# A change to a kernel

A Trainium2 kernel in raw Bass. Each change is traced through the code before it is run; then its result is given, and at the end why.

## The inputs

From the reference program:

~~~python
D_MODEL = 1024
BATCH = 1
SEQ = 256
DEPTH = 1
CHUNK = 64
N_MEM = 256
EPS = 1e-6
SB_HEADS = 8
SB_HEAD_DIM = 64
SB_WIDTH = SB_HEADS * SB_HEAD_DIM
SB_Q_BLOCK = 128
GDN_HEADS = 4
GDN_HEAD_DIM = 128
GDN_WIDTH = GDN_HEADS * GDN_HEAD_DIM
CONV_WIDTH = 4
X_HEADS = 4
X_HEAD_DIM = D_MODEL // X_HEADS
PEER_HEADS = 8
PEER_KEYS = 128
PEER_EXPERTS = PEER_KEYS * PEER_KEYS
PEER_TOPK = 16
PEER_QDIM = 256
PEER_TOKEN_BLOCK = 128
IN_SPLIT_SIZES = (SB_WIDTH, SB_WIDTH, SB_WIDTH, GDN_WIDTH, GDN_WIDTH, GDN_WIDTH, GDN_WIDTH,
                  GDN_HEADS, GDN_HEADS, D_MODEL, D_MODEL)
IN_COLS = 3 * SB_WIDTH + 4 * GDN_WIDTH + 2 * GDN_HEADS + 2 * D_MODEL
GLA_HEADS = 4
GLA_DK = 128
GLA_DV = 128
GLA_LOWRANK = 16
GLA_TAU = 16.0
GLA_QK = GLA_HEADS * GLA_DK
GLA_V = GLA_HEADS * GLA_DV
SGU_GROUPS = 4
SGU_GROUP_DIM = 128
SGU_BLOCK = 128
SGU_W = SGU_GROUPS * SGU_GROUP_DIM
PEER_DKEY = 256
PEER_NKEYS = 128
PEER_EXPERTS_2 = PEER_NKEYS * PEER_NKEYS
def setup_inputs(seed=0):
    out = dict(first_inputs(seed))
    for name, value in second_inputs(seed + 1).items():
        if name != "x":
            out[name + "_2"] = value
    return out
def setup_inputs(seed=0):
    import zlib
    import numpy as np
    out = dict(_drawn_inputs(seed))
    spreads = {}
    factors = {'g_cross': 3.327,
     'g_mem': 2.79,
     'gla_norm_g_2': 67.424,
     'sgu_ln_g_2': 154.462,
     'sgu_ln_b_2': 156.218,
     'sgu_b_2': 74.261,
     'g_peer': 3.065,
     'norm2_g_2': 21.175}
    for name, (base, spread) in spreads.items():
        noise = np.random.default_rng([zlib.crc32(name.encode()), seed]).standard_normal(out[name].shape)
        drawn = base * np.exp(spread * noise) if base else spread * noise
        out[name] = __import__('jax').numpy.asarray(drawn.astype(out[name].dtype))
    for name, factor in factors.items():
        out[name] = (out[name] * factor).astype(out[name].dtype)
    return out
~~~

## The kernel

This version passes the check below. Parts that the changes do not touch are left out, as marked.

~~~python
from contextlib import ExitStack
import concourse.bass as bass
from concourse import mybir
ALU = mybir.AluOpType
ACT = mybir.ActivationFunctionType
AX = mybir.AxisListType
F32 = mybir.dt.float32
F32R = mybir.dt.float32r
I32 = mybir.dt.int32
U32 = mybir.dt.uint32
P = 128
S = 256
NT = S // P
D = 1024
KD = D // P
BANK = 512
# ... lines 17 to 25 left out
TAPS = 4
XH, XD = 4, 256
NM = 256
PH, TOPK, NK = 8, 16, 128
LOWRANK = 16
GLA_TAU = 16.0
RAW, SPLIT, PARTS = 4, 2, 2
UNIT_COLS = 2 * P
UNIT = KD * UNIT_COLS
# ... lines 35 to 46 stand in the diff
        self.sem, self.base, self.n = sem, 0, 0
    def up(self, by=1):
        self.n += by
        return by
    def at(self, k):
        return self.base + k
# ... lines 53 to 60 stand in the diff
    def named(self, name):
# ... lines 62 to 71 stand in the diff
    def load_gains(self, sp):
        while self.gains_loaded < min(len(self.gains), self.gains_used + GAIN_SLOTS):
            k = self.gains_loaded
            sig = self.named(f"gain_in{k % GAIN_SLOTS}")
            sp.dma_start(self.gain[:, k % GAIN_SLOTS, :],
                         self.gains[k].partition_broadcast(P)).then_inc(sig.sem, sig.up(16))
            self.gains_loaded += 1
# ... lines 79 to 115 stand in the diff
        return t[:, m % SPLIT, b * n:(b + 1) * n]
    def raw_part(self, m, b):
        n = self.units[m][1] * self.units[m][2] // PARTS
        return self.raw(m)[:, b * n:(b + 1) * n]
    def high(self, act, upto):
# ... lines 121 to 130 stand in the diff
                                      ACT.Copy).then_inc(self.named("weights_high").sem, 1)
            self.high_parts += 1
    def low(self, v, upto):
        while self.low_parts < upto:
            m, b = divmod(self.low_parts, PARTS)
            v.wait_ge(self.named("weights_high").sem, self.low_parts + 1)
            self.nc.vector.tensor_tensor(self.part(self.w_lo, m, b), self.raw_part(m, b), self.part(self.w_hi, m, b).bitcast(F32),
                                         ALU.subtract).then_inc(self.named("weights_low").sem, 1)
            self.low_parts += 1
    def split_weights(self, m):
        kt, cols = self.units[m][1:]
        return tuple(t[:, m % SPLIT, 0:kt * cols].rearrange("p (k n) -> p k n", k=kt) for t in (self.w_hi, self.w_lo))
class Filler:
    def __init__(self, K, src, units, dsts):
        self.K, self.src, self.units, self.dsts = K, src, units, dsts
        self.out = K.named("filled")
        self.out_base, self.chunk, self.evacuations = self.out.n, 0, 0
        done = K.named("projected")
# ... lines 149 to 151 left out
        K = self.K
        ps, mm = K.ps, K.nc.tensor.matmul
        done = K.named("projected")
# ... lines 155 to 161 left out
                pe.wait_ge(K.named("weights_low").sem, PARTS * m + quarter // 2 + 1)
# ... lines 163 to 171 left out
        act.wait_ge(self.K.named("projected").sem, self.K.used_at[self.units[u]])
# ... lines 173 to 175 left out
def stage_setup(K, A):
    nc = K.nc
# ... lines 178 to 185 stand in the diff
            sp.dma_start(K.X[:, :, :], A["x"].rearrange("(t p) d -> p t d", p=P)).then_inc(x_in.sem, x_in.up(16))
# ... lines 187 to 251 left out
        def _(v):
# ... lines 253 to 256 left out
            for b in range(2):
                r = slice(b * CH, (b + 1) * CH)
                for dst, src in ((K.id64, K.ident), (K.up64, K.upper), (K.low64, K.lower)):
                    nc.vector.tensor_copy(dst[r, :], src[r, r]).then_inc(blocks.sem, blocks.up())
                nc.vector.tensor_copy(K.level64[r, :, :], K.level[r, :, r]).then_inc(blocks.sem, blocks.up())
            v.wait_ge(params_out.sem, params_out.at(2))
            nc.vector.memset(K.sgu_wT[CH:P, :, 0:CH], 0.0).then_inc(params_out.sem, params_out.up())
# ... lines 264 to 270 stand in the diff
def stage_norm(K, items, sp_extra=None):
    nc = K.nc
    ps = K.ps
    sq_act, sq_vec, std, inv = K.named("mean_square_act"), K.named("mean_square_vec"), K.named("std"), K.named("inv_std")
    normed, t_ps = K.named("normed"), K.named("transposed_psum")
    t_act, t_vec = K.named("transposed_act"), K.named("transposed_vec")
# ... lines 277 to 341 left out
def cols_jobs(K, units, src, dst, op, engine, arg=None, scale=1.0):
    out, c = [], 0
    for n in units:
        cols = K.units[n][2]
# ... lines 346 to 354 left out
def rows_jobs(K, units, src, dst, op, engine, scale=1.0):
    out, c = [], 0
    for n in units:
        cols = K.units[n][2]
# ... lines 359 to 361 left out
def stage_project(K, jobs, splits=(), split_waits={}, conv=None, norm_next=False, sigmoid=None):
    nc = K.nc
    ps = K.ps
    done, e_act, e_vec, step, wlo, s_hi, s_lo, padded, taps, silu, gate = (K.named(n) for n in (
        "projected", "evacuated_act", "evacuated_vec", "evacuation_step", "weights_low",
        "operand_high", "operand_low", "conv_padded", "conv_taps", "conv_silu", "gate_sigmoid"))
# ... lines 368 to 379 left out
    first = [j for j in range(len(jobs)) if j == 0 or jobs[j][1] != jobs[j - 1][1]]
# ... lines 381 to 387 stand in the diff
            K.load_gains(sp)
            K.reload(sp, prefetch)
# ... lines 390 to 491 left out
def stage_stick_breaking(K, qT, kT, v_rows, o_pair, fill):
    nc = K.nc
    ps = K.ps
    G = 4
    NG = SB_HEADS // G
# ... lines 497 to 503 stand in the diff
        aw = lg
# ... lines 505 to 625 left out
def stage_delta_rule(K, cv, gzT, ba, o_pair, fill, gate, x_rows):
    nc = K.nc
    ps = K.ps
    sg = K.named
    NB = NT * GH
    with ExitStack() as ctx, nc.Block() as block:
        def sb(name, shape, dt=F32):
            return K.sb("gd_" + name, shape, dt, ctx)
# ... lines 634 to 640 left out
        last = fill.units[-1]
# ... lines 642 to 646 left out
        X_, XT, ZT = (sb(n, [P, NT, GH, CH]) for n in ("X", "XT", "ZT"))
# ... lines 648 to 652 left out
        states, scaled = kr, vb[:, 0, :, :]
# ... lines 654 to 666 stand in the diff
            "gd_rhs", "gd_beta_decayed", "gd_solved_psum", "gd_w_psum", "gd_solved", "gd_w", "gd_q_decayed"))
# ... lines 668 to 674 stand in the diff
# ... lines 675 to 1057 left out
def stage_cross_attention(K, qT, kT, v_rows, o_pair):
    nc = K.nc
    ps = K.ps
    sg = K.named
# ... lines 1062 to 1068 stand in the diff
        m_ = K.sb("x_m", [P, NT, XH], ctx=ctx)
# ... lines 1070 to 1117 left out
        def _(act):
# ... lines 1119 to 1124 left out
            for c in range(KD // 2):
                act.wait_ge(o_ps.sem, o_ps.at(c + 1))
                nc.scalar.activation(o_pair[0][:, 2 * c:2 * c + 2, :], ps[:, c, :].rearrange("p (c s) -> p c s", s=S),
                                     ACT.Copy).then_inc(o_out.sem, o_out.up())
    K.end_stage()
def stage_gla_sgu(K, qT, kr, vr, rT, alT, suT, sv, ya_pair, yb_pair, fill):
    nc = K.nc
    ps = K.ps
# ... lines 1133 to 1141 stand in the diff
        zl, lg, ek = (sb(n, [P, NT, GW]) for n in ("z", "lg", "ek"))
        kd = lg
        dc = sb("dc", [P, NT, GH, 2])
        St = sb("S", [P, NCH, GH, P])
# ... lines 1146 to 1262 left out
        def _(act):
# ... lines 1264 to 1297 left out
            for n, (y, pair) in enumerate(((ybT, yb_pair), (yaT, ya_pair))):
                act.wait_ge(y_made.sem, y_made.at(1 + n))
                ac.activation(pair[0][:, :, :], y[:, :, :], ACT.Copy).then_inc(y_high.sem, y_high.up())
            fill.evacuate(act, ACT.Sigmoid)
# ... lines 1302 to 1308 stand in the diff
    HEADS = NT * PH
    ROWS = HEADS * TOPK
    PER_T = PH * TOPK
    FIRST_LAST = ROWS - TOPK
# ... lines 1313 to 1331 stand in the diff
        scores = sb("scores", [P, NT, 2 * PH * NK])
        idx = sb("idx", [P, NT, PH * TOPK], I32)
# ... lines 1334 to 1338 left out
        eq = sb("eq", [P, 2, TOPK, TOPK])
        sel = sb("sel", [P, 2, TOPK])
# ... lines 1341 to 1349 stand in the diff
        hidden, active, weight = (sb(n, [P, 2, TOPK]) for n in ("hidden", "active", "weight"))
        c1 = cand[:, :, :].rearrange("p a b -> p (a b)")
        c2 = cand2[:, :, :].rearrange("p a b -> p (a b)")
# ... lines 1353 to 1373 stand in the diff
        def _(v):
            ve = nc.vector
            def top_k(g, part):
                T, h = divmod(g, PH)
                hs = scores[:, T, h * 2 * NK:(h + 1) * 2 * NK].rearrange("p (a n) -> p a n", a=2)
                def after(n):
# ... lines 1380 to 1386 stand in the diff
                    ve.max(tv[:, 1, 0:8], hs[:, 1, :]).then_inc(tk.sem, 1)
                    after(1)
# ... lines 1389 to 1459 left out
            v.wait_ge(std.sem, std.at(1))
            ve.reciprocal(iv[:, :], sd[:, :]).then_inc(inv.sem, inv.up())
            v.wait_ge(sg(f"gain_in{gain_slot}").sem, 16 * gain_load)
            v.wait_ge(inv.sem, inv.at(1))
# ... lines 1464 to 1481 stand in the diff
                    v.wait_ge(u_in[i % RING].sem, u_in[i % RING].at(16 * (i // RING + 1)))
                    if i >= 2:
# ... lines 1484 to 1499 stand in the diff
                j = FIRST_LAST + s
# ... lines 1501 to 1523 stand in the diff
                nc.scalar.activation(gate[:, g % 2, :], shifted[:, g % SHIFTS, :], ACT.Exp,
                                     accum_out=gsum[:, g % 2:g % 2 + 1]).then_inc(g_exp.sem, 1)
                nc.scalar.activation(K.unread[:, :], K.ones[:, 0:1], gelu).then_inc(ready.sem, 1)
            def tokens_out(T):
                nc.scalar.activation(tokens(T), K.XN[:, T, :], ACT.Copy).then_inc(x_ps.sem, 1)
            nc.scalar.activation(K.XN[:, 0, :], K.X[:, 0, :], ACT.Square, scale=float(D) ** -0.5,
                                 accum_out=ss[:, 0:1]).then_inc(sq_act.sem, sq_act.up())
# ... lines 1531 to 1565 stand in the diff
                act.wait_ge(wts.sem, wts.at(g + 1))
                for s in range(TOPK):
# ... lines 1568 to 1571 left out
                    if n >= DIAGS:
                        act.wait_ge(pe_used.sem, pe_used.at(n - DIAGS + 1))
                    nc.scalar.activation(diag[:, n % DIAGS, :], K.ident[:, :], ACT.Copy,
# ... lines 1575 to 1588 stand in the diff
            def gather_u(i):
# ... lines 1590 to 1643 stand in the diff
            for n in range(nkeys):
                last = nc.tensor.transpose(ps[:, 4 + n // 4, (n % 4) * P:(n % 4 + 1) * P], sk[:, n, :], K.ident[:, :])
            last.then_inc(sk_ps.sem, sk_ps.up())
            for j in range(2 * NT):
                T, half = divmod(j, 2)
                pe.wait_ge(normed.sem, normed.at(T + 1))
                for k in range(4):
# ... lines 1651 to 1686 stand in the diff
    nc = K.nc
# ... lines 1688 to 1694 left out
def program(nc, A, out):
    with ExitStack() as root:
        K = Core(nc, root)
# ... lines 1698 to 1706 stand in the diff
        K.in_chunk = sb("in_chunk", [P, 2, P])
        K.id64, K.up64, K.low64 = (sb(name, [P, CH]) for name in ("id64", "up64", "low64"))
        K.level64 = sb("level64", [P, len(LEVELS), CH])
        K.eps, K.unread = sb("eps", [P, 1]), sb("unread", [P, 1])
        K.iota16i, K.iota16 = sb("iota16i", [P, TOPK], I32), sb("iota16", [P, TOPK])
        K.NPROW = TAPS * 3 * GH + 1 + GH
        K.prow, K.pcol = sb("prow", [64, P]), sb("pcol", [P, 64])
        K.gdn_gain = K.pcol[:, TAPS * 3 * GH:TAPS * 3 * GH + 1]
        K.gla_gain = K.pcol[:, TAPS * 3 * GH + 1:K.NPROW]
        K.wgu = sb("wgu", [LOWRANK, GW])
        K.a_log, K.a_exp, K.dt_bias = sb("a_log", [P, GH]), sb("a_exp", [P, GH]), sb("dt_bias", [P, GH])
        K.sgu_wT = sb("sgu_wT", [P, GH, P])
        K.gains = [A[n] for n in ("g_mix", "g_cross", "g_mem", "g_peer", "g_final", "norm1_g", "norm2_g", "final_g")]
# ... lines 1720 to 1722 left out
        add = K.add_units
        u_conv, u_sb, u_gz, u_ba = add(W1, 3 * SB_W, 3 * GW), add(W1, 0, 3 * SB_W), add(W1, 3 * SB_W + 3 * GW, GW), add(W1, 3 * SB_W + 4 * GW, 2 * GH)
        u_gate1 = add(W1, gates1, 2 * D)
# ... lines 1726 to 1740 stand in the diff
# ... lines 1741 to 1754 left out
        with ExitStack() as c:
# ... lines 1756 to 1767 left out
                        raw = sb("raw", [P, 3 * GH, S + TAPS - 1], ctx=c4)
# ... lines 1769 to 1779 left out
# ... lines 1780 to 1788 stand in the diff
                def loads(sp):
                    sp.dma_start(mem[:, :, :], A["mem"].rearrange("(t p) d -> p t d", p=P)).then_inc(mem_in.sem, mem_in.up(16))
                    sp.dma_start(sk1[:, :, :], A["peer_subkeys"].rearrange("c n d -> n c d")).then_inc(sk_dma.sem, sk_dma.up(16))
# ... lines 1792 to 1802 left out
# ... lines 1803 to 1812 stand in the diff
# ... lines 1813 to 1819 left out
                with ExitStack() as c3:
# ... lines 1821 to 1832 left out
# ... lines 1833 to 1839 stand in the diff
    "x": (S, D), "mem": (NM, D), "g_mix": (D,), "w_in": (D, 3 * SB_W + 4 * GW + 2 * GH + 2 * D),
# ... lines 1841 to 1856 left out
    arrays, A = {}, {}
    for name, shape in _SHAPES.items():
        arrays["in_" + name] = _np.ascontiguousarray(inputs[name]).reshape(shape)
        ap = nc.dram_tensor("in_" + name, shape, F32, kind="ExternalInput").ap()
        A[name if name in _KEEP or not name.endswith("_2") else name[:-2]] = ap
# ... lines 1862 to 1865 left out
~~~

## The check

Each version is built for the chip and then run in the instruction-level simulator with its race detector on. The run must end, and the outputs must be finite and agree with the reference within bounds. A version can fail by a data race, a semaphore race, a deadlock, NaN or inf, wrong values, a read of memory that it has not written, or a refusal by the build. The simulator fills memory that was never written with NaN and refuses most reads of bytes that still belong to an earlier tile.

## Change 1, to the kernel above

~~~diff
--- before.py
+++ after.py
@@ -35,12 +35,11 @@
 CHUNKS = 8
 GAIN_SLOTS = 2
 TK_STEPS, TK_PARTS, TK_SHIFTED = 27, 8, 18
-RING = 8
-LAG = 16
+RING, VRING = 8, 20
+QSTEPS = PH + 1
 DIAGS = 12
 LAST_VEC = [2, 5, 7, 10, 13, 15]
 SHIFTS = 3
-LOW_AT = [3, 8, 18, 34, 50]
 LEVELS = [1, 2, 4, 8, 16, 32]
 class Signal:
     def __init__(self, sem):
@@ -53,8 +52,7 @@
 class Core:
     def __init__(self, nc, ctx):
         self.nc, self.ctx, self.signals, self.names = nc, ctx, {}, {}
-        self.units, self.slot_of, self.loaded, self.load_limit = [], [], 0, 0
-        self.own_arrival, self.raw_query, self.query_ends = {}, None, []
+        self.units, self.loaded, self.load_limit = [], 0, 0
         self.used_at, self.high_parts, self.low_parts, self.reloads = {}, 0, 0, 0
         self.gains, self.gains_loaded, self.gains_used = [], 0, 0
         self.ps = ctx.enter_context(nc.psum_tensor("ps", [P, BANKS, BANK], F32))
@@ -62,10 +60,15 @@
         if name not in self.signals:
             self.signals[name] = Signal(self.ctx.enter_context(self.nc.semaphore(name)))
         return self.signals[name]
-    def sb(self, name, shape, dt=F32, ctx=None):
+    def sb(self, name, shape, dt=F32, ctx=None, side=None):
         n = self.names[name] = self.names.get(name, 0) + 1
         name = name if n == 1 else f"{name}_{n}"
-        return (ctx or self.ctx).enter_context(self.nc.sbuf_tensor(name, shape, dt))
+        return (ctx or self.ctx).enter_context(self.nc.sbuf_tensor(name, shape, dt, side=side))
+    def open_layer(self):
+        layer = ExitStack()
+        self.XNT = tuple(self.sb(n, [P, KD, S], F32R, layer) for n in ("XNT_high", "XNT_low"))
+        self.w_hi, self.w_lo = (self.sb(n, [P, SPLIT, UNIT], F32R, layer) for n in ("w_hi", "w_lo"))
+        return layer
     def end_stage(self):
         for s in self.signals.values():
             s.base = s.n
@@ -79,37 +82,28 @@
     def sqrt_table(self):
         sig = self.named("sqrt_table")
         self.nc.scalar.activation(self.unread[:, :], self.ones[:, 0:1], ACT.Sqrt).then_inc(sig.sem, sig.up())
-    def add_units(self, w, c0, cols, width=UNIT_COLS, ring=None):
+    def add_units(self, w, c0, cols, width=UNIT_COLS):
         kt = w.shape[0] // P
         first = len(self.units)
         for c in range(c0, c0 + cols, width):
             n = min(width, c0 + cols - c)
-            in_ring = ring is None or len(self.units) - first < ring
-            self.slot_of.append(sum(1 for r in self.slot_of if r is not None) if in_ring else None)
             self.units.append((w.rearrange("(k p) n -> p k n", p=P)[:, :, c:c + n], kt, n))
         return list(range(first, len(self.units)))
     def raw(self, m):
         kt, cols = self.units[m][1:]
-        if self.slot_of[m] is None:
-            return self.raw_query[:, 0:kt * cols]
-        return self.wring[:, self.slot_of[m] % RAW, 0:kt * cols]
+        return self.wring[:, m % RAW, 0:kt * cols]
     def load_unit(self, sp):
-        while self.loaded < len(self.units) and self.slot_of[self.loaded] is None:
-            self.loaded += 1
-        if self.loaded >= min(len(self.units), self.load_limit):
+        if self.loaded >= self.load_limit:
             return
         m = self.loaded
         view, kt, _cols = self.units[m]
-        sig = self.named(f"weights_in{self.slot_of[m] % RAW}")
+        sig = self.named(f"weights_in{m % RAW}")
         sp.dma_start(self.raw(m).rearrange("p (k n) -> p k n", k=kt), view).then_inc(sig.sem, 16)
         self.loaded += 1
-    def next_limit(self, after):
-        return min([len(self.units)] + [e for e in self.query_ends if e > after + 1])
     def reload(self, sp, upto):
         while self.reloads < upto:
-            if self.slot_of[self.reloads] is not None:
-                sp.wait_ge(self.named("weights_low").sem, PARTS * (self.reloads + 1))
-                self.load_unit(sp)
+            sp.wait_ge(self.named("weights_low").sem, PARTS * (self.reloads + 1))
+            self.load_unit(sp)
             self.reloads += 1
     def part(self, t, m, b):
         n = self.units[m][1] * self.units[m][2] // PARTS
@@ -121,10 +115,7 @@
         while self.high_parts < upto:
             m, b = divmod(self.high_parts, PARTS)
             if b == 0:
-                if self.slot_of[m] is None:
-                    act.wait_ge(self.named("query_weights_in").sem, self.own_arrival[m])
-                else:
-                    act.wait_ge(self.named(f"weights_in{self.slot_of[m] % RAW}").sem, 16 * (self.slot_of[m] // RAW + 1))
+                act.wait_ge(self.named(f"weights_in{m % RAW}").sem, 16 * (m // RAW + 1))
                 if m >= SPLIT:
                     act.wait_ge(self.named("projected").sem, self.used_at[m - SPLIT])
             self.nc.scalar.activation(self.part(self.w_hi, m, b), self.raw_part(m, b),
@@ -178,8 +169,8 @@
     ps = K.ps
     const = K.named("constants")
     x_in, params_in = K.named("x_in"), K.named("params_in")
-    params_ps, params_out = K.named("params_in_psum"), K.named("params_in_sbuf")
-    chk, blocks = K.named("pool_step"), K.named("diagonal_blocks")
+    params_ps, params_out = K.named("rows_psum"), K.named("rows_out")
+    chk, blocks = K.named("pool_step"), K.named("diagonals")
     with nc.Block() as block:
         @block.sync
         def _(sp):
@@ -264,7 +255,7 @@
         @block.scalar
         def _(act):
             act.wait_ge(params_in.sem, 16 * 7)
-            nc.scalar.activation(K.a_exp[:, :], K.a_log[:, :], ACT.Exp).then_inc(K.named("a_exp_out").sem, K.named("a_exp_out").up())
+            nc.scalar.activation(K.a_exp[:, :], K.a_log[:, :], ACT.Exp).then_inc(K.named("gate_exp").sem, K.named("gate_exp").up())
             act.wait_ge(chk.sem, chk.n)
             K.sqrt_table()
     K.end_stage()
@@ -381,7 +372,7 @@
     last_unit = jobs[-1][1]
     for j, job in enumerate(jobs):
         K.used_at[job[1]] = done.n + j + 1
-    prefetch = min(last_unit + 2, len(K.units))
+    prefetch = min(last_unit + 2, K.load_limit)
     with nc.Block() as block:
         @block.sync
         def _(sp):
@@ -497,7 +488,7 @@
     A, R = G * S, G * (S + P)
     z_ps, z_even, abs_out, sp_done, sp_masked, suffix, a_step, v_exp, masked, o_ps, o_out, o_low = (K.named(n) for n in (
         "att_scores", "sb_even_scores", "sb_abs", "softplus", "sb_softplus_masked", "suffix_psum", "log_step", "att_weights",
-        "sb_weights_masked", "heads_out_psum", "heads_out", "heads_out_low"))
+        "sb_weights_masked", "heads_out_psum", "heads_out", "operand_low"))
     with ExitStack() as ctx, nc.Block() as block:
         lg = K.sb("sb_log", [P, NG, R], ctx=ctx)
         sp_ = K.sb("sb_sp", [P, NG, R], ctx=ctx)
@@ -654,13 +645,13 @@
         q_, k_, v_ = (cv[:, GH * n:GH * (n + 1), :] for n in range(3))
         egq, oT = k_, v_
         rows_ps, rows_out, squares, norm_ps, norm_inv, k_n, q_n = (sg(n) for n in (
-            "gd_rows_psum", "gd_rows", "gd_squares", "gd_norm_psum", "gd_norm_inverse", "gd_k_normalised", "gd_q_normalised"))
+            "rows_psum", "rows_out", "gd_squares", "gd_norm_psum", "inv_std", "normed", "gd_q_normalised"))
         dt_added, gate_exp, softplus, g_step, g_ready, beta_step, beta_rdy, gb_ready = (sg(n) for n in (
-            "gd_dt_added", "gd_gate_exp", "softplus", "gd_g_step", "gd_g", "gd_beta_step", "gd_beta", "gd_g_spread"))
+            "decay_logits", "gate_exp", "softplus", "gd_g_step", "gd_g", "gd_beta_step", "gd_beta", "gd_g_spread"))
         cum_ps, gc_ps, gc_all, cum_out, col_exp, diff_rdy, expo, dec, gc_exp = (sg(n) for n in (
-            "gd_cum_psum", "gd_cum_chunk_psum", "gd_cum_all_psum", "gd_cum", "gd_cum_exp", "gd_difference", "gd_exponents", "decays", "gd_cum_all_exp"))
+            "gd_cum_psum", "gd_cum_chunk_psum", "gd_cum_all_psum", "gd_cum", "cum_exp", "gd_difference", "gd_exponents", "decays", "gd_cum_all_exp"))
         gram_k, gram_q, masks, low_beta, A_rdy, qk_rdy, kt_ps, kt_out = (sg(n) for n in (
-            "gd_gram_k", "gd_gram_q", "gd_masked_gram", "gd_low_beta", "gd_A", "gd_qk", "gd_k_rows_psum", "gd_k_rows"))
+            "gd_gram_k", "gd_gram_q", "gd_masked_gram", "gd_low_beta", "gd_A", "gd_qk", "keys_psum", "keys_out"))
         q_lev, x_first, z_ps, z_out, xT_ps, x_ps, xT_out, x_out = (sg(n) for n in (
             "gd_level_A", "gd_first_x_psum", "gd_z_psum", "gd_z", "gd_xT_psum", "gd_x_psum", "gd_xT", "gd_x"))
         rhs, be_rdy, sol_ps, w_ps, sol_out, w_out, qdec = (sg(n) for n in (
@@ -668,7 +659,7 @@
         ws_ps, v_new, kv_ps, scaled_rdy, state, o_ps, o_out = (sg(n) for n in (
             "gd_ws_psum", "gd_v_new", "kv_psum", "gd_state_scaled", "state", "heads_out_psum", "heads_out"))
         o_sq, on_ps, on_ln, on_inv, o_gain, o_gated, o_high, o_low = (sg(n) for n in (
-            "heads_squares", "heads_norm_psum", "gd_o_norm_ln", "heads_norm_inverse", "gd_o_gain", "gd_o_gated", "heads_out_high", "heads_out_low"))
+            "heads_squares", "heads_norm_psum", "gd_o_norm_ln", "heads_norm_inverse", "gd_o_gain", "gated_out", "operand_high", "operand_low"))
         gated, x_in = sg("gate_sigmoid"), sg("x_in")
         def bc(col, w):
             return col.unsqueeze(len(col.shape)).to_broadcast(list(col.shape) + [w])
@@ -1062,7 +1053,7 @@
     sc = float(XD) ** -0.5
     s_ps, mx, nmx, ex, den, w_rdy, wt_ps, wt_out, o_ps, o_out, o_low = (sg(n) for n in (
         "att_scores", "x_max", "x_neg_max", "softmax_exp", "softmax_inverse_sum", "att_weights", "transposed_psum", "transposed_vec",
-        "heads_out_psum", "heads_out", "heads_out_low"))
+        "heads_out_psum", "heads_out", "operand_low"))
     with ExitStack() as ctx, nc.Block() as block:
         pr = K.sb("x_p", [P, NT, XH, NM], ctx=ctx)
         pT = K.sb("x_pT", [P, NM // P, XH, S], ctx=ctx)
@@ -1133,9 +1124,9 @@
     sg = K.named
     (lo_ps, z_rdy, l_rdy, la_rdy, sfx, kdec, kdr, kv_ps, st, o_ps, o_out, osq, on_ps, on_sd, vs,
      mean, var, lsd, vn_r, mix, y_made, y_high) = (sg(n) for n in (
-         "gl_logits", "gl_z", "log_step", "gl_log_decay", "suffix_psum", "decays", "gl_k_decayed", "kv_psum", "state",
+         "decay_logits", "gl_z", "log_step", "gl_log_decay", "suffix_psum", "decays", "cum_exp", "kv_psum", "state",
          "heads_out_psum", "heads_out", "heads_squares", "heads_norm_psum", "heads_norm_inverse", "evacuation_step",
-         "gl_mean", "mean_square_act", "std", "normed", "gl_mixed", "gl_y", "heads_out_high"))
+         "gl_mean", "mean_square_act", "std", "normed", "gl_mixed", "gated_out", "operand_high"))
     with ExitStack() as ctx, nc.Block() as block:
         def sb(name, shape, dt=F32):
             return K.sb("gl_" + name, shape, dt, ctx)
@@ -1302,7 +1293,7 @@
             K.high(act, PARTS * (f[-1] + 2))
             fill.evacuate(act, ACT.Sigmoid)
     K.end_stage()
-def stage_peer(K, units, wq, sk, nkeys, sk_dma, table_u, table_v, gelu):
+def stage_peer(K, wq, sk, nkeys, sk_dma, table_u, table_v, gelu):
     nc = K.nc
     ps = K.ps
     sg = K.named
@@ -1313,19 +1304,15 @@
     nb = -(-nkeys // 4)
     sq_act, sq_vec, std, inv, normed, t_ps, t_act, t_vec = (sg(n) for n in (
         "mean_square_act", "mean_square_vec", "std", "inv_std", "normed", "transposed_psum", "transposed_act", "transposed_vec"))
-    sk_ps, sk_out, q_out, s_ps, s_out = (sg("key_" + n) for n in ("psum", "T", "query", "scores", "scores_out"))
-    p_in, p_hi, p_lo, done = sg("query_weights_in"), sg("weights_high"), sg("weights_low"), sg("projected")
-    n0 = units[0]
-    for p, m in enumerate(units):
-        K.used_at[m] = done.n + p + 1
-        if p >= 2:
-            K.own_arrival[m] = p_in.n + 16 * (p - 1)
+    sk_ps, sk_out = sg("keys_psum"), sg("keys_out")
+    q_out, s_ps, s_out = (sg("key_" + n) for n in ("query", "scores", "scores_out"))
+    q_in, done = [sg(n) for n in ("first_query_in", "second_query_in", "other_queries_in")], sg("projected")
     u_used, pe_used, vec_used = sg("u_used"), sg("v_used_pe"), sg("v_used_vec")
     u_in = [sg(f"u_in{g}") for g in range(RING)]
-    v_in = [sg(f"v_in{g}") for g in range(RING)]
+    v_in = [sg(f"v_in{g}") for g in range(VRING)]
     tk, picked = sg("topk_step"), sg("experts_picked")
     g_exp, g_inv, act_r, wts, dia, out_r, ready, x_ps = (sg(n) for n in (
-        "softmax_exp", "softmax_inverse_sum", "ex_activated", "ex_weights", "ex_diagonal", "ex_added", "ex_table_ready", "ex_tokens_in_psum"))
+        "softmax_exp", "softmax_inverse_sum", "ex_activated", "ex_weights", "diagonals", "ex_added", "ex_table_ready", "ex_tokens_in_psum"))
     with ExitStack() as ctx, nc.Block() as block:
         def sb(name, shape, dt=F32):
             return K.sb("ex_" + name, shape, dt, ctx)
@@ -1341,9 +1328,9 @@
         shifted = sb("shifted", [P, SHIFTS, TOPK])
         ss, sd, iv = sb("ss", [P, NT]), sb("sd", [P, NT]), sb("iv", [P, NT])
         qT = sb("query", [P, 2, 2, S])
-        K.raw_query = sb("raw_query", [P, UNIT])
+        xT = sb("xT", [P, KD, S])
         ub = K.wring.rearrange("p a b -> p (a b)").rearrange("p (r d) -> p r d", d=D)
-        vbuf = sb("v", [P, RING, D])
+        vbuf = sb("v", [P, VRING, D])
         uj = (sb("uj", [P, D])[:, :], K.XN[:, 0, :])
         diag = sb("diag", [P, DIAGS, P])
         gate, gsum, ginv = sb("gate", [P, 2, TOPK]), sb("gsum", [P, 2]), sb("ginv", [P, 2])
@@ -1353,21 +1340,29 @@
         gain_slot, gain_load = K.gains_used % GAIN_SLOTS, K.gains_used // GAIN_SLOTS + 1
         def tokens(T):
             return ps[:, 2 * NT + 2 * T:2 * NT + 2 * T + 2, :].rearrange("p b c -> p (b c)")
+        def query_weights(p):
+            if p < 2:
+                flat = K.wring[:, p, :]
+            else:
+                flat = vbuf[:, RING + 2 * (p - 2):RING + 2 * (p - 1), :].rearrange("p r d -> p (r d)")
+            return flat.rearrange("p (k n) -> p k n", k=KD)
+        def step(k):
+            return (0, k, k + 1) if k < NT else (k - 1, 0, NT)
+        def query_bank(k):
+            return k if k < NT else 6 + k % 2
         def on_vector(j):
             return j >= FIRST_LAST and j - FIRST_LAST in LAST_VEC
         def on_tensor(j):
             return j if j < FIRST_LAST else FIRST_LAST + sum(1 for i in range(FIRST_LAST, j) if not on_vector(i))
         def v_arrived(eng, j):
-            eng.wait_ge(v_in[j % RING].sem, v_in[j % RING].at(16 * (j // RING + 1)))
+            eng.wait_ge(v_in[j % VRING].sem, v_in[j % VRING].at(16 * (j // VRING + 1)))
         @block.sync
         def _(sp):
             K.load_gains(sp)
-            for p in range(2, PH):
-                if p > 2:
-                    sp.wait_ge(p_lo.sem, PARTS * (n0 + p))
-                sp.dma_start(K.raw(n0 + p).rearrange("p (k n) -> p k n", k=KD), K.units[n0 + p][0]).then_inc(p_in.sem, 16)
+            for p in range(PH):
+                sp.dma_start(query_weights(p), wq.rearrange("(k p) n -> p k n", p=P)[:, :, p * UNIT_COLS:(p + 1) * UNIT_COLS]
+                             ).then_inc(q_in[min(p, 2)].sem, 16)
             sp.wait_ge(u_used.sem, u_used.at(ROWS))
-            K.reloads, K.load_limit = units[-1] + 1, K.next_limit(units[-1])
             for _n in range(RAW):
                 K.load_unit(sp)
         @block.vector
@@ -1380,7 +1375,7 @@
                     v.wait_ge(tk.sem, tk.at(TK_STEPS * g + n))
                 if part == 0:
                     if T == 0:
-                        v.wait_ge(s_out.sem, s_out.at(h + 1))
+                        v.wait_ge(s_out.sem, s_out.at(h + 2 if h else 1))
                     if g:
                         v.wait_ge(picked.sem, picked.at(g))
                     ve.max(tv[:, 0, 0:8], hs[:, 0, :]).then_inc(tk.sem, 1)
@@ -1464,18 +1459,12 @@
             for T in range(NT):
                 ve.scalar_tensor_tensor(out=K.XN[:, T, :], in0=K.X[:, T, :], scalar=iv[:, T:T + 1], in1=K.gain[:, gain_slot, :],
                                         op0=ALU.mult, op1=ALU.mult).then_inc(normed.sem, normed.up())
-            for j in range(2 * NT):
-                T, half = divmod(j, 2)
-                v.wait_ge(t_act.sem, t_act.at(j + 1))
-                hi, lo = (x[:, half * 4:half * 4 + 4, T * P:(T + 1) * P] for x in K.XNT)
-                ve.tensor_tensor(lo, ps[:, j, :].rearrange("p (k t) -> p k t", k=4), hi.bitcast(F32),
-                                 ALU.subtract).then_inc(t_vec.sem, t_vec.up())
-            K.low(v, PARTS * (n0 + 2))
+            for T in range(NT):
+                v.wait_ge(t_ps.sem, t_ps.at(2 * T + 2))
+                ve.tensor_copy(xT[:, 4:8, T * P:(T + 1) * P],
+                               ps[:, 2 * NT + 2 * T + 1, :].rearrange("p (k t) -> p k t", k=4)).then_inc(t_vec.sem, t_vec.up())
             for part in range(TK_PARTS):
                 top_k(0, part)
-            K.low(v, PARTS * (n0 + 3))
-            for part in range(TK_PARTS):
-                top_k(1, part)
             for g in range(HEADS):
                 for s in range(TOPK):
                     i = g * TOPK + s
@@ -1484,16 +1473,17 @@
                         v.wait_ge(u_used.sem, u_used.at(i - 1))
                     if i % PER_T == 0:
                         v.wait_ge(x_ps.sem, x_ps.at(g // PH + 1))
-                    ve.scalar_tensor_tensor(out=uj[i % 2], in0=ub[:, i % RING, :], scalar=1.0, in1=tokens(g // PH),
+                    ve.scalar_tensor_tensor(out=uj[i % 2], in0=ub[:, (i + 4) % RING, :], scalar=1.0, in1=tokens(g // PH),
                                             op0=ALU.mult, op1=ALU.mult, accum_out=hidden[:, g % 2, s:s + 1]).then_inc(u_used.sem, 1)
                     if s == 0 and g:
                         weigh(g - 1)
-                    elif g + 2 < HEADS and 1 <= s <= TK_PARTS:
-                        top_k(g + 2, s - 1)
                     elif g == PH + 2 and s == TOPK - 2:
                         add_tokens(0)
-                    if i in LOW_AT:
-                        K.low(v, PARTS * (n0 + 4 + LOW_AT.index(i)))
+                    for at, n in ((1, 1), (13, 2), (22, 3)):
+                        if 0 <= i - at < TK_PARTS:
+                            top_k(n, i - at)
+                    if g >= 2 and g + 2 < HEADS and 1 <= s <= TK_PARTS:
+                        top_k(g + 2, s - 1)
             weigh(HEADS - 1)
             v.wait_ge(wts.sem, wts.at(HEADS))
             for n, s in enumerate(LAST_VEC):
@@ -1501,23 +1491,25 @@
                 v_arrived(v, j)
                 if n:
                     v.wait_ge(vec_used.sem, vec_used.at(n))
-                ve.scalar_tensor_tensor(out=K.X[:, NT - 1, :], in0=vbuf[:, j % RING, :], scalar=weight[:, (HEADS - 1) % 2, s:s + 1],
+                ve.scalar_tensor_tensor(out=K.X[:, NT - 1, :], in0=vbuf[:, j % VRING, :], scalar=weight[:, (HEADS - 1) % 2, s:s + 1],
                                         in1=K.X[:, NT - 1, :], op0=ALU.mult, op1=ALU.add).then_inc(vec_used.sem, 1)
             v.wait_ge(vec_used.sem, vec_used.at(len(LAST_VEC)))
             add_tokens(NT - 1)
         @block.scalar
         def _(act):
-            def high(p):
-                K.high(act, PARTS * (n0 + p + 1))
-            def query(p):
-                act.wait_ge(done.sem, done.at(p + 1))
-                if p >= 2:
-                    act.wait_ge(s_ps.sem, s_ps.at(p - 1))
-                nc.scalar.activation(qT[:, p % 2, :, :], ps[:, 6 + p % 2, :].rearrange("p (c t) -> p c t", c=2),
+            def query(k):
+                _p, t0, t1 = step(k)
+                act.wait_ge(done.sem, done.at(k + 1))
+                if k >= 2:
+                    act.wait_ge(s_ps.sem, s_ps.at(k - 1))
+                nc.scalar.activation(qT[:, k % 2, :, t0 * P:t1 * P],
+                                     ps[:, query_bank(k), :].rearrange("p (c t) -> p c t", c=2)[:, :, t0 * P:t1 * P],
                                      ACT.Copy).then_inc(q_out.sem, 1)
-            def scored(p):
-                act.wait_ge(s_ps.sem, s_ps.at(p + 1))
-                nc.scalar.activation(scores[:, :, 2 * p * NK:2 * (p + 1) * NK], ps[:, 2 + p % 2, :].rearrange("p (t c) -> p t c", t=NT),
+            def scored(k):
+                p, t0, t1 = step(k)
+                act.wait_ge(s_ps.sem, s_ps.at(k + 1))
+                nc.scalar.activation(scores[:, t0:t1, 2 * p * NK:2 * (p + 1) * NK],
+                                     ps[:, 2 + k % 2, :].rearrange("p (t c) -> p t c", t=NT)[:, t0:t1, :],
                                      ACT.Copy).then_inc(s_out.sem, 1)
             def gate_exp(g):
                 act.wait_ge(tk.sem, tk.at(TK_STEPS * g + TK_SHIFTED))
@@ -1531,35 +1523,28 @@
             act.wait_ge(sq_act.sem, sq_act.at(1))
             act.wait_ge(sq_vec.sem, sq_vec.at(NT - 1))
             nc.scalar.activation(sd[:, :], ss[:, :], ACT.Sqrt, bias=K.eps[:, 0:1]).then_inc(std.sem, std.up())
-            high(0)
-            for j in range(2 * NT):
-                T, half = divmod(j, 2)
-                act.wait_ge(t_ps.sem, t_ps.at(j + 1))
-                nc.scalar.activation(K.XNT[0][:, half * 4:half * 4 + 4, T * P:(T + 1) * P],
-                                     ps[:, j, :].rearrange("p (k t) -> p k t", k=4), ACT.Copy).then_inc(t_act.sem, t_act.up())
-            high(1)
             for b in range(nb):
                 k = min(4, nkeys - 4 * b)
                 act.wait_ge(sk_ps.sem, sk_ps.at(1))
-                nc.scalar.activation(sk[:, 4 * b:4 * b + k, :], ps[:, 4 + b, 0:k * P].rearrange("p (k n) -> p k n", k=k),
+                nc.scalar.activation(sk[:, 4 * b:4 * b + k, :], ps[:, b, 0:k * P].rearrange("p (k n) -> p k n", k=k),
                                      ACT.Copy).then_inc(sk_out.sem, sk_out.up())
-            act.wait_ge(sk_out.sem, sk_out.at(nb))
-            tokens_out(0)
+            for T in range(NT):
+                act.wait_ge(t_ps.sem, t_ps.at(2 * T + 1))
+                nc.scalar.activation(xT[:, 0:4, T * P:(T + 1) * P], ps[:, 2 * NT + 2 * T, :].rearrange("p (k t) -> p k t", k=4),
+                                     ACT.Copy).then_inc(t_act.sem, t_act.up())
             query(0)
             scored(0)
-            high(2)
+            act.wait_ge(t_act.sem, t_act.at(1))
+            act.wait_ge(t_vec.sem, t_vec.at(1))
+            tokens_out(0)
             query(1)
             scored(1)
             gate_exp(0)
-            high(3)
-            query(2)
-            scored(2)
-            high(4)
-            query(3)
-            scored(3)
-            high(5)
-            query(4)
-            scored(4)
+            for k in range(2, QSTEPS):
+                query(k)
+                scored(k)
+            act.wait_ge(q_out.sem, q_out.at(QSTEPS))
+            tokens_out(1)
             for g in range(HEADS):
                 act.wait_ge(u_used.sem, u_used.at(TOPK * (g + 1)))
                 nc.scalar.activation(active[:, g % 2, :], hidden[:, g % 2, :], gelu).then_inc(act_r.sem, 1)
@@ -1575,14 +1560,6 @@
                                          scale=weight[:, g % 2, s:s + 1]).then_inc(dia.sem, 1)
                 if g + 1 < HEADS:
                     gate_exp(g + 1)
-                if 5 + g < PH:
-                    if 6 + g < PH:
-                        high(6 + g)
-                    query(5 + g)
-                    scored(5 + g)
-                elif 5 + g == PH:
-                    act.wait_ge(q_out.sem, q_out.at(PH))
-                    tokens_out(1)
             K.sqrt_table()
         @block.gpsimd
         def _(pool):
@@ -1590,54 +1567,65 @@
                 g, s = divmod(i, TOPK)
                 if s == 0:
                     pool.wait_ge(picked.sem, picked.at(g + 1))
-                if i == 0:
-                    pool.wait_ge(p_lo.sem, PARTS * (n0 + 2))
+                if 4 <= i < RING:
+                    pool.wait_ge(done.sem, done.at(i // 2))
                 if i >= RING:
                     pool.wait_ge(u_used.sem, u_used.at(i - RING + 1))
-                nc.gpsimd.indirect_dma_start(ub[:, i % RING, :], None, table_u, bass.IndirectOffsetOnAxis(
+                nc.gpsimd.indirect_dma_start(ub[:, (i + 4) % RING, :], None, table_u, bass.IndirectOffsetOnAxis(
                     ap=idx[:, g // PH, i % PER_T:i % PER_T + 1], axis=0)).then_inc(u_in[i % RING].sem, 16)
             def gather_v(j):
-                if j >= RING:
-                    if on_vector(j - RING):
-                        pool.wait_ge(vec_used.sem, vec_used.at(LAST_VEC.index(j - RING - FIRST_LAST) + 1))
+                if RING <= j < VRING:
+                    pool.wait_ge(done.sem, done.at(j // 2))
+                if j >= VRING:
+                    if on_vector(j - VRING):
+                        pool.wait_ge(vec_used.sem, vec_used.at(LAST_VEC.index(j - VRING - FIRST_LAST) + 1))
                     else:
-                        pool.wait_ge(pe_used.sem, pe_used.at(on_tensor(j - RING) + 1))
-                nc.gpsimd.indirect_dma_start(vbuf[:, j % RING, :], None, table_v, bass.IndirectOffsetOnAxis(
-                    ap=idx[:, j // PER_T, j % PER_T:j % PER_T + 1], axis=0)).then_inc(v_in[j % RING].sem, 16)
-            for i in range(LAG):
+                        pool.wait_ge(pe_used.sem, pe_used.at(on_tensor(j - VRING) + 1))
+                nc.gpsimd.indirect_dma_start(vbuf[:, j % VRING, :], None, table_v, bass.IndirectOffsetOnAxis(
+                    ap=idx[:, j // PER_T, j % PER_T:j % PER_T + 1], axis=0)).then_inc(v_in[j % VRING].sem, 16)
+            for i in range(RING):
                 gather_u(i)
-            for i in range(LAG, ROWS):
+            for j in range(RING):
+                gather_v(j)
+            j = RING
+            for i in range(RING, ROWS):
                 gather_u(i)
-                gather_v(i - LAG)
-            for j in range(ROWS - LAG, ROWS):
+                if not (VRING <= i < VRING + TOPK or i >= ROWS - TOPK) or i % 2:
+                    gather_v(j)
+                    j += 1
+            for j in range(j, ROWS):
                 gather_v(j)
         @block.tensor
         def _(pe):
             mm = nc.tensor.matmul
-            def query(p):
-                hi, lo = K.split_weights(n0 + p)
-                pe.wait_ge(p_hi.sem, PARTS * (n0 + p + 1))
-                if p >= 2:
-                    pe.wait_ge(q_out.sem, q_out.at(p - 1))
+            def query(k):
+                p, t0, t1 = step(k)
+                w = query_weights(p)
+                if k == 0:
+                    pe.wait_ge(q_in[0].sem, q_in[0].at(16))
+                    pe.wait_ge(sk_out.sem, sk_out.at(nb))
+                elif k == NT:
+                    pe.wait_ge(q_in[1].sem, q_in[1].at(16))
+                elif k == NT + 1:
+                    pe.wait_ge(q_in[2].sem, q_in[2].at(16 * (PH - 2)))
+                pe.wait_ge(t_act.sem, t_act.at(min(k + 1, NT)))
+                pe.wait_ge(t_vec.sem, t_vec.at(min(k + 1, NT)))
+                if k >= 4:
+                    pe.wait_ge(q_out.sem, q_out.at(k - 1))
                 for c in range(2):
                     for i in range(KD):
-                        for m, x in enumerate(K.XNT):
-                            mm(ps[:, 6 + p % 2, c * S:(c + 1) * S], hi[:, i, c * P:(c + 1) * P], x[:, i, :],
-                               start=c == 0 and i == 0 and m == 0, stop=False, skip_group_check=True)
-                pe.wait_ge(p_lo.sem, PARTS * (n0 + p + 1))
-                for c in range(2):
-                    for i in range(KD):
-                        last = mm(ps[:, 6 + p % 2, c * S:(c + 1) * S], lo[:, i, c * P:(c + 1) * P], K.XNT[0][:, i, :],
-                                  start=False, stop=i == KD - 1, skip_group_check=True)
+                        last = mm(ps[:, query_bank(k), c * S + t0 * P:c * S + t1 * P], w[:, i, c * P:(c + 1) * P],
+                                  xT[:, i, t0 * P:t1 * P], start=c == 0 and i == 0, stop=i == KD - 1, skip_group_check=True)
                 last.then_inc(done.sem, 1)
-            def score(p):
-                pe.wait_ge(q_out.sem, q_out.at(p + 1))
-                if p >= 2:
-                    pe.wait_ge(s_out.sem, s_out.at(p - 1))
-                for T in range(NT):
+            def score(k):
+                p, t0, t1 = step(k)
+                pe.wait_ge(q_out.sem, q_out.at(k + 1))
+                if k >= 2:
+                    pe.wait_ge(s_out.sem, s_out.at(k - 1))
+                for T in range(t0, t1):
                     for c in range(2):
                         at = (T * 2 + c) * NK
-                        last = mm(ps[:, 2 + p % 2, at:at + NK], qT[:, p % 2, c, T * P:(T + 1) * P], sk[:, (2 * p + c) % nkeys, :],
+                        last = mm(ps[:, 2 + k % 2, at:at + NK], qT[:, k % 2, c, T * P:(T + 1) * P], sk[:, (2 * p + c) % nkeys, :],
                                   start=True, stop=True)
                 last.then_inc(s_ps.sem, 1)
             pe.wait_ge(sk_dma.sem, sk_dma.at(0))
@@ -1651,36 +1639,31 @@
                     last = nc.tensor.transpose(ps[:, j, k * P:(k + 1) * P], K.XN[:, T, (half * 4 + k) * P:(half * 4 + k + 1) * P],
                                                K.ident[:, :])
                 last.then_inc(t_ps.sem, t_ps.up())
-            pe.wait_ge(t_vec.sem, t_vec.at(2 * NT))
-            pe.wait_ge(sk_out.sem, sk_out.at(nb))
-            for p in range(5):
-                query(p)
-                score(p)
+            for k in range(QSTEPS):
+                query(k)
+                score(k)
             for j in range(ROWS):
-                g, s = divmod(j, TOPK)
-                if 5 + g < PH and s == TOPK // 2:
-                    query(5 + g)
-                if 5 + g < PH and s == TOPK // 2 + 2:
-                    score(5 + g)
                 if on_vector(j):
                     continue
                 T, n = j // PER_T, on_tensor(j)
                 pe.wait_ge(dia.sem, dia.at(n + 1))
                 v_arrived(pe, j)
                 if j == PER_T:
-                    pe.wait_ge(s_out.sem, s_out.at(PH))
+                    pe.wait_ge(s_out.sem, s_out.at(QSTEPS))
                 ends = j == PER_T - 1 or n == ROWS - len(LAST_VEC) - 1
                 for c in range(2):
-                    last = mm(ps[:, 2 * T + c, :], diag[:, n % DIAGS, :], vbuf[:, j % RING, c * BANK:(c + 1) * BANK],
+                    last = mm(ps[:, 2 * T + c, :], diag[:, n % DIAGS, :], vbuf[:, j % VRING, c * BANK:(c + 1) * BANK],
                               start=j % PER_T == 0, stop=ends)
                 last.then_inc(pe_used.sem, 1)
         for sig, by in ((tk, TK_STEPS * HEADS), (picked, HEADS), (u_used, ROWS), (pe_used, ROWS - len(LAST_VEC)),
                         (vec_used, len(LAST_VEC)), (dia, ROWS - len(LAST_VEC)), (out_r, NT), (x_ps, NT), (g_exp, HEADS), (g_inv, HEADS),
-                        (act_r, HEADS), (wts, HEADS), (ready, HEADS), (p_in, 16 * (PH - 2)),
-                        (done, PH), (q_out, PH), (s_ps, PH), (s_out, PH)):
+                        (act_r, HEADS), (wts, HEADS), (ready, HEADS), (q_in[0], 16), (q_in[1], 16), (q_in[2], 16 * (PH - 2)),
+                        (done, QSTEPS), (q_out, QSTEPS), (s_ps, QSTEPS), (s_out, QSTEPS)):
             sig.up(by)
-        for sig in u_in + v_in:
+        for sig in u_in:
             sig.up(16 * ROWS // RING)
+        for n, sig in enumerate(v_in):
+            sig.up(16 * len(range(n, ROWS, VRING)))
     K.gains_used += 1
     K.end_stage()
 def stage_store(K, out):
@@ -1698,9 +1681,7 @@
         sb = K.sb
         K.X = sb("X", [P, NT, D])
         K.XN = sb("XN", [P, NT, D])
-        K.XNT = (sb("XNT_high", [P, KD, S], F32R), sb("XNT_low", [P, KD, S], F32R))
         K.wring = sb("wring", [P, RAW, UNIT])
-        K.w_hi, K.w_lo = sb("w_hi", [P, SPLIT, UNIT], F32R), sb("w_lo", [P, SPLIT, UNIT], F32R)
         K.gain = sb("gain", [P, GAIN_SLOTS, D])
         K.ident, K.ones, K.neg_ones, K.neg_tri, K.upper, K.lower, K.same = (
             sb(name, [P, P]) for name in ("ident", "ones", "neg_ones", "neg_tri", "upper", "lower", "same"))
@@ -1726,15 +1707,13 @@
         u_up1 = add(A["w_sb_up"], 0, D, BANK), add(A["w_gdn_up"], 0, D, BANK)
         u_mix = add(A["w_mix_out"], 0, D)
         u_cq, u_ckv, u_co = add(A["w_cq"], 0, D), add(A["w_ckv"], 0, 2 * D), add(A["w_co"], 0, D)
-        u_pq1 = add(A["w_pq"], 0, 2 * D, ring=2)
         u_q2, u_k2, u_v2, u_r2 = (add(W2, n * GW, GW) for n in range(4))
         u_al, u_su, u_sv = add(W2, 4 * GW, P, P), add(W2, 4 * GW + LOWRANK, GW), add(W2, 5 * GW + LOWRANK, GW)
         u_gate2 = add(W2, gates2, GW) + add(W2, gates2 + D, D) + add(W2, gates2 + GW, GW)
         u_up2 = add(A["w_branch_a"], 0, D, BANK), add(A["w_branch_b"], 0, D, BANK)
         u_out2 = add(A["w_out"], 0, D)
-        u_pq2 = add(A["peer_wq"], 0, 2 * D, ring=2)
-        K.query_ends = [u_pq1[2], u_pq2[2]]
-        K.load_limit = K.next_limit(0)
+        K.load_limit = u_q2[0]
+        layer = K.open_layer()
         with ExitStack() as c:
             K.sgu_raw = sb("sgu_raw", [P, GH, P], ctx=c)
             K.level = sb("level", [P, len(LEVELS), P], ctx=c)
@@ -1780,9 +1759,9 @@
             merge(u_up1, u_mix, o_sb, o_g, gA, gB, gB)
         sk_dma, mem_in, rows_dma = K.named("keys_in"), K.named("mem_in"), K.named("second_rows_in")
         with ExitStack() as c:
-            sk2 = sb("sk2", [P, 2, P], ctx=c)
+            sk2 = sb("sk2", [P, 2, P], ctx=c, side="right")
             first_keys = ExitStack()
-            sk1 = sb("sk1", [P, 2 * PH, P], ctx=first_keys)
+            sk1 = sb("sk1", [P, 2 * PH, P], ctx=first_keys, side="right")
             with ExitStack() as c2:
                 qT, kT, memN = sb("xa_q", [P, KD, S], ctx=c2), sb("xa_k", [P, KD, S], ctx=c2), sb("memN", [P, NT, D], ctx=c2)
                 vr = memN
@@ -1803,10 +1782,13 @@
                 pair = K.XNT
                 stage_cross_attention(K, qT, kT, vr, pair)
                 stage_project(K, rows_jobs(K, u_co, pair, K.X, "add", "V"), norm_next=True)
-            stage_peer(K, u_pq1, A["w_pq"], sk1, 2 * PH, sk_dma, A["peer_u"], A["peer_v"], ACT.Gelu)
+            layer.close()
+            K.load_limit = len(K.units)
+            stage_peer(K, A["w_pq"], sk1, 2 * PH, sk_dma, A["peer_u"], A["peer_v"], ACT.Gelu)
+            first_keys.close()
+            layer = K.open_layer()
             stage_norm(K, [(K.X, K.XN, None)])
             K.X, K.XN = K.XN, K.X
-            first_keys.close()
             with ExitStack() as c2:
                 K.bgate, K.ln_g, K.ln_b, K.sgu_bias = (sb(n, [P, GW], ctx=c2) for n in ("bgate", "ln_g", "ln_b", "sgu_bias"))
                 def second_rows(sp):
@@ -1833,7 +1815,8 @@
                     fill = Filler(K, K.XNT, u_gate2[2:8], [gates[:, c:c + 2, :] for c in (8, 10, 12, 14, 4, 6)])
                     stage_gla_sgu(K, q2, k2, v2, r2, al, su, sv, ya, yb, fill)
                 merge(u_up2, u_out2, ya, yb, gA, gB, gB)
-            stage_peer(K, u_pq2, A["peer_wq"], sk2, 2, sk_dma, A["peer_u_2"], A["peer_v_2"], ACT.Gelu_apprx_tanh)
+            layer.close()
+            stage_peer(K, A["peer_wq"], sk2, 2, sk_dma, A["peer_u_2"], A["peer_v_2"], ACT.Gelu_apprx_tanh)
         stage_norm(K, [(K.X, K.XN, None)])
         stage_store(K, out)
 _SHAPES = {
~~~

### Trace

**1. Hunks.**
- Constants: RING 8, VRING 20, QSTEPS 9. LAG and LOW_AT are gone.
- Core: `slot_of` and the query bookkeeping go. `sb` gains `side`. `open_layer` holds XNT, w_hi and w_lo.
- Loader: `raw`, `load_unit`, `reload` and `high` use slot `m % RAW` and `load_limit`.
- Setup, attention, delta, gla: semaphore names are shared between stages.
- Project: `prefetch` is bounded by `load_limit`.
- Peer declarations: `q_in` of three, 20 `v_in`, xT, a 20-slot vbuf, `query_weights`, `step`, `query_bank`.
- Peer sync: eight query weight DMAs.
- Peer vector: copies banks 5 and 7 into xT; new top_k schedule; ub slot `(i + 4) % RING`.
- Peer scalar: keys read from banks `b`, xT from banks 4 and 6; nine query/score steps up front; `tokens_out(1)` moves earlier.
- Peer pool: new waits on `done`, new interleave.
- Peer tensor: fp32 query matmuls into `query_bank(k)`; nine steps; new final counts.
- Program: unit list without query weights, layer closed around each peer stage, keys on the right side.

**2. Space.** Growth in peer: vbuf 12 × 4096 = 49152 bytes, xT 8 × 256 × 4 = 8192, total 57344. Removed there: XNT 16384, w_hi and w_lo 32768, raw_query 8192, total 57344. The peer peak is unchanged. Left-side allocations close in stack order: c2 closes before `layer.close()`, and the peer's own tensors close before `open_layer()`. On the right, sk1 opens after sk2 and closes first.

**3. Ring accounting.** At the end of layer one, `prefetch = min(last_unit + 2, K.load_limit)` equals `u_q2[0]`, so reloads and loaded both stop there. The peer sync queue then loads four units after `u_used.at(ROWS)`, into slots `m % 4`. `high` waits for `16 * (m // RAW + 1)`, and each unit is now loaded in its slot exactly once. The next `reload` waits for unit u_q2[0] to be lowered, then loads u_q2[0]+4 into the same slot. The counts agree.

**4. Do u gathers overwrite query weights?** Weights p=0 fill ub rows 0,1 and p=1 rows 2,3. Gathers i=0..3 go to rows 4..7. i=4,5 go to rows 0,1 and wait `done.at(2)`; steps k=0,1 are both p=0. i=6,7 go to rows 2,3 and wait `done.at(3)`, step k=2, which is p=1. `pool.wait_ge(done.sem, done.at(i // 2))` closes it.

**5. v gathers.** p=2 occupies slots 8,9 and is step k=3, so done reaches 4; j=8,9 wait 4. p=7 occupies slots 18,19 and is k=8; j=18,19 wait 9. A middle slot, j=13: p=4, k=5, wait 6. For j=20, `pe_used.at(1)` frees slot 0. The arrival count for j=20 is 32 on v_in[0], with totals from `len(range(n, ROWS, VRING))`. These match.

**6. Deadlock question on the pool queue.** At i=8..19 one v is gathered per u, so j=8..19. From i=20 to 35 only odd i gathers; i=21 takes j=20 and needs pe_used 1. That needs wts 1, from `weigh(0)` at vector i=16. u(16) was already issued; its `picked` 2 comes from top_k(1), placed at i=1..8. No cycle appears.

**7. top_k waits.** h=0 waits s_out 1 (k=0, token block 0), h=1 waits 3 (k=2), h=7 waits 9. Groups 8..15 follow those on the same queue. top_k(2) runs at i=13..20, (3) at 22..29, (4) at 33..40. The order is increasing.

**8. PSUM transposes: who writes the banks now read?** Scalar reads keys with `ps[:, b, 0:k * P]`, banks 0..3 for nkeys=16. The tensor loop that produces them lies between two hunks and is unchanged: `nc.tensor.transpose(ps[:, 4 + n // 4, ...], sk[:, n, :], ...)`, banks 4..7. The normed transposes still go to `ps[:, j, ...]`, j=0..3, a context line of the last tensor hunk. Their readers now take banks `2 * NT + 2 * T` (4 and 6, scalar) and `2 * NT + 2 * T + 1` (5 and 7, vector). Is there an unprinted edit moving the writes? The hunk starting at old line 1590 ends at 1643, and the next starts at 1651; the seven printed lines 1644 to 1650 sit between. The offset is −12 on both sides (1643→1631, 1651→1639) and no hunk covers these lines, so nothing was changed there.

**9. Consequence for order.** Scalar passes `act.wait_ge(sk_ps.sem, sk_ps.at(1))`, which orders it only after the key transposes in banks 4..7, and then reads bank 0, columns 0..511. The tensor engine, having passed its keys, waits only `normed.at(1)` and writes bank 0 with the j=0 transposes over the same 512 columns. `normed` depends on `std`, which scalar increments before the key reads, so normed says nothing about those reads. Neither engine waits on the other between these accesses: sk_out is awaited by the tensor engine only in `query(0)`, and t_ps by scalar only after the key copies. Banks 1..3 have the same shape with j=1..3, j=2 and 3 waiting `normed.at(2)`. The Trainium skill's page on PSUM says two engines on one bank and quadrant at once raise a collision, reads included, and that semaphores must guard by bank. Here there is no guard.

**10. Values too.** Scalar would place old bank contents or token transposes into sk, while xT would receive transposed keys. Scores and expert choices would be wrong even with lucky timing. The banks were used by earlier stages, so never-written memory is not the evident first symptom.

**11. Remaining PSUM places.** `tokens_out(0)` writes banks 4,5 after t_act 1 and t_vec 1, which cover the reads of those banks. Query k=0,1 uses banks 0,1 after sk_out 4. k=2 and 3 use banks 6 and 7 and wait t_act and t_vec 2. k=4 onward waits `q_out.at(k - 1)`, freeing the bank of k−2. `tokens_out(1)` follows `q_out.at(QSTEPS)`. The accumulating matmuls into banks 2,3 at j=128 wait s_out 9. Banks 0,1 from j=0 follow dia, which scalar issues after all query copies. All of this fits keys in 0..3 and tokens in 4..7, a layout the writers do not follow.

**12. Matmul operands.** w and xT are both fp32 in SBUF. `start` occurs only for c=0,i=0 of a bank; the c=1 columns find their bits clear and overwrite. Legal.

**13. Weighing.** The unordered scalar read and tensor write of bank 0 in the first peer stage exists on every schedule and comes before any wrong output is compared. Wrong values rank second. The forecast is a data race on PSUM banks 0..3.

Verdict before the run: it fails with a data race (chance of passing: 3 in 100).

### Result

The version failed with a data race.

~~~text
PsumBankConflict: PSUM bank conflict (core 0): PE WRITE(ps) and the earlier Activation READ(ps) both use PSUM bank 0, partitions 0-31, and nothing orders them: the earlier instruction is Activation instruction #225 and engine PE is only synchronized with Activation instructions through #224.
Prior Instruction I-6349 : ACT Activation wait:S[keys_psum]>=3 out=[dt.float32@sk1_set:[[2048, 128], [1, 512]]] in=[dt.float32@ps_set:[[4096, 128], [1, 512]], 0, 1, 0] func=ActivationFunctionType.Copy  update:S[keys_out]++1
Current Instruction I-9067 :  PE Matmult wait:S[normed]>=8 out=[dt.float32@ps_set:[[4096, 128], [1, 128]]] in=[dt.float32@ident_set:[[128, 128], [1, 128]], dt.float32@XN_set:[[2048, 128], [1, 128]]] start_tensor_calc=True stop_tensor_calc=True is_transpose=True tile_size=(128, 128) tile_position=(0, 0) 
~~~

## Trying a fix

Steps 8 and 9 found this: bank 0, Activation #225 waiting `keys_psum` >= 3 and PE's transpose waiting `normed` >= 8, synchronized only through #224. The writers must follow the readers; moving the readers back would collide with the new query banks and `tokens_out(0)`.

~~~diff
--- before.py
+++ after.py
@@ -1631,5 +1631,5 @@
             pe.wait_ge(sk_dma.sem, sk_dma.at(0))
             for n in range(nkeys):
-                last = nc.tensor.transpose(ps[:, 4 + n // 4, (n % 4) * P:(n % 4 + 1) * P], sk[:, n, :], K.ident[:, :])
+                last = nc.tensor.transpose(ps[:, n // 4, (n % 4) * P:(n % 4 + 1) * P], sk[:, n, :], K.ident[:, :])
             last.then_inc(sk_ps.sem, sk_ps.up())
             for j in range(2 * NT):
@@ -1637,5 +1637,5 @@
                 pe.wait_ge(normed.sem, normed.at(T + 1))
                 for k in range(4):
-                    last = nc.tensor.transpose(ps[:, j, k * P:(k + 1) * P], K.XN[:, T, (half * 4 + k) * P:(half * 4 + k + 1) * P],
+                    last = nc.tensor.transpose(ps[:, 2 * NT + j, k * P:(k + 1) * P], K.XN[:, T, (half * 4 + k) * P:(half * 4 + k + 1) * P],
                                                K.ident[:, :])
                 last.then_inc(t_ps.sem, t_ps.up())
~~~

Keys now fill banks 0 to 3 and token blocks banks 4 to 7, as the copies read them, so no token transpose touches a key bank. Queries in banks 0 and 1 wait for `sk_out`, and those in 6 and 7 for both token copies. No count or space changes. The remaining risk is a fault in the second layer or in left-out lines, which the first race hid; it looks small. Chance of passing: 88 in 100.

The patched version passed the check.

The patched version passed, so the unordered pair is gone and the second layer ran clean too; it was not run on a chip. The two edits were not tested apart. The patch cures the fault, adds no wait and gives up nothing. "moving the readers back would collide" is false: with keys in banks 4 to 7 and tokens in 0 to 3, the printed waits and Scalar's queue order free each bank before its reuse, so the readers were another place to mend (not run).

## Why change 1 failed

The deciding rule, in the message and on the Trainium skill's PSUM page, is that two engines' accesses to one bank and quadrant must be ordered, reads included. Before the change no wait between the key copies and the token transposes was needed: keys were written and read in banks 4 to 7, tokens in 0 to 3. The change swapped the banks of the readers alone and left the writers.

A chip would be harmed. Overlap raises `PSUM_COLLISION` with wrong data. Without overlap, `sk` and `xT` still take the wrong banks (not run).

The trace in hindsight. Steps 8 and 9 decided the case and hold: step 8 set the unchanged writers against the moved readers and found that no hunk covers the lines between, and step 9 named the exact pair that the run reported. The wrong values of step 10 were not run. The pass of the patched version also supports the space, ring and queue closures of steps 2 to 7 for the simulator.

To carry over. When a change renumbers the PSUM banks that readers or writers use, set every writer of those banks beside its reader, unchanged lines between hunks included. Then check that each reuse of a bank by another engine is ordered after the last access that it must follow, and not only after an earlier instruction of that access's engine.
